# A change to a kernel

A Trainium2 kernel in raw Bass. Each change is traced through the code before it is run; then its result is given, and at the end why.

## The inputs

From the reference program:

~~~python
D_MODEL = 1024
BATCH = 1
SEQ = 256
DEPTH = 2
N_MIXERS = 2
N_EVEN = (DEPTH + 1) // 2
N_ODD = DEPTH // 2
NORM_EPS = 1e-6
RWKV_HEAD_DIM = 64
RWKV_HEADS = D_MODEL // RWKV_HEAD_DIM
LORA_DECAY = 64
LORA_AAA = 64
LORA_MV = 32
LORA_GATE = 160
LNX_EPS = 64e-5
N_SHIFT_MIX = 6
S5_GROUP = 16
S5_GROUPS = D_MODEL // S5_GROUP
S5_STATE = 64
S5_DT_MIN = 1e-3
S5_DT_MAX = 1e-1
S5_EIG_MAX = -1e-4
D_FF = 2816
N_EXPERTS = 8
TOP_K = 2
D_EXPERT = 3584
MOE_BLOCK = 256
kernel_name = 'rwkv7_s5_moe_hybrid'
~~~

The reference program's inputs, by name, type and shape:

~~~text
x: float32 [1, 256, 1024]
norm_mix: float32 [2, 1024]
norm_ffn: float32 [2, 1024]
final_norm: float32 [1024]
rwkv_mu: float32 [1, 6, 1024]
rwkv_w_rkv: float32 [1, 3, 1024, 1024]
rwkv_w0: float32 [1, 1024]
rwkv_w1: float32 [1, 1024, 64]
rwkv_w2: float32 [1, 64, 1024]
rwkv_a0: float32 [1, 1024]
rwkv_a1: float32 [1, 1024, 64]
rwkv_a2: float32 [1, 64, 1024]
rwkv_g1: float32 [1, 1024, 160]
rwkv_g2: float32 [1, 160, 1024]
rwkv_k_k: float32 [1, 1024]
rwkv_k_a: float32 [1, 1024]
rwkv_r_k: float32 [1, 16, 64]
rwkv_lnx_w: float32 [1, 1024]
rwkv_lnx_b: float32 [1, 1024]
rwkv_w_o: float32 [1, 1024, 1024]
rwkv_v0: float32 [0, 1024]
rwkv_v1: float32 [0, 1024, 32]
rwkv_v2: float32 [0, 32, 1024]
s5_lam_re: float32 [1, 64, 64]
s5_lam_im: float32 [1, 64, 64]
s5_log_step: float32 [1, 64]
s5_b_re: float32 [1, 64, 64, 16]
s5_b_im: float32 [1, 64, 64, 16]
s5_c_re: float32 [1, 64, 16, 64]
s5_c_im: float32 [1, 64, 16, 64]
s5_d: float32 [1, 1024]
s5_w_glu: float32 [1, 1024, 2048]
s5_b_glu: float32 [1, 2048]
ffn_gate: float32 [1, 1024, 2816]
ffn_up: float32 [1, 1024, 2816]
ffn_down: float32 [1, 2816, 1024]
moe_router: float32 [1, 1024, 8]
moe_gate: float32 [1, 8, 1024, 3584]
moe_up: float32 [1, 8, 1024, 3584]
moe_down: float32 [1, 8, 3584, 1024]
~~~

## The kernel

This version passes the check below. Parts that the changes do not touch are left out, as marked.

~~~python
from contextlib import ExitStack
import math
import numpy as np
import concourse.bass as bass
from concourse import mybir
F32 = mybir.dt.float32
I32 = mybir.dt.int32
U32 = mybir.dt.uint32
ALU = mybir.AluOpType
ACT = mybir.ActivationFunctionType
F32R = mybir.dt.float32r
AX_X = mybir.AxisListType.X
P = 128
D = 1024
T = 256
KC = D // P
HEADS, HD = 16, 64
FF, FE, NEXP = 2816, 3584, 8
STATES = 64
CH = 64
NORM_EPS, LNX_EPS = 1e-6, 64e-5
DECAY = math.exp(-0.5)
MAGIC = 1.5 * 2.0 ** 23
TWO_PI = 6.283185
# ... lines 25 to 31 stand in the diff
NQ = 4
CHUNKS = T // STEP
FM = FE // P
NP = FM // 2
PAIR_SLOT = (0, 1, 2, 3, 0, 1, 2, 0, 1, 2, 0, 1, 2, 3)
WIDE, NARROW = 3 * D, 2 * D
LEVELS = 6
PARAMS = ["mix0", "mix1", "ffn0", "ffn1", "final", "mu0", "mu1", "mu2", "mu3", "mu4", "mu5", "w0", "a0",
          "k_k", "k_a", "r_k", "ln_w", "ln_b", "s5_d", "glu_a", "glu_b"]
C_ID, C_ONE, C_HEAD, C_M2, C_EYE, C_LVL = 0, 128, 256, 384, 512, 576
# ... lines 42 to 48 left out
SUM = slice(32, 32 + HEADS)
# ... lines 50 to 71 left out
def build(nc, xT, prm_d, con_d, wsq, wffn, wglu, wmoe, lora1_d, lora2_d, s5p_d, s5b_d, s5c_d, rout_d, out_d):
    with ExitStack() as ctx:
        base = 16512
        usable = 229368
        def at(name, shape, dt, off_kb=None, off=None):
            o = base + (int(off_kb * 1024) if off is None else off)
            n = int(np.prod(shape[1:])) * 4
            assert o + n <= usable, (name, o, n)
            return nc.alloc_sbuf_tensor_at(name, shape, dt, offset=o)
        names = {}
        def S(name):
            if name not in names:
# ... lines 84 to 89 stand in the diff
        WLO = at("WLO", [P, 2, WIDE], F32R, 48)
        GLUW = at("GLUW", [P, NGLU, NARROW], F32, 8)
        HT = at("HT", [P, KC, T], F32, 72)
        CON = at("CON", [P, C_END], F32, 80)
        PRM = at("PRM", [P, len(PARAMS) * KC], F32, off=80 * 1024 + C_END * 4)
        NT_OFF = 80 * 1024 + C_END * 4 + len(PARAMS) * KC * 4
        NT = at("NT", [P, T], F32, off=NT_OFF)
        ROUT = at("ROUT", [P, KC, 8], F32, off=NT_OFF + T * 4)
        RG = (NT_OFF + T * 4 + KC * 8 * 4 + 1023) // 1024
# ... lines 99 to 101 left out
        VV = at("VV", [P, KC, T], F32, r(16))
        SG = at("SG", [P, KC, T], F32, r(24))
        AG = at("AG", [P, KC, T], F32, r(32))
        KK = at("KK", [P, KC, T], F32, r(40))
        CS = at("CS", [P, KC, T], F32, r(48))
        WD = at("WD", [P, KC, T], F32, r(56))
        XW = at("XW", [P, KC, T], F32, r(48))
        XA = at("XA", [P, KC, T], F32, r(56))
        XK = at("XK", [P, KC, T], F32, r(64))
# ... lines 111 to 116 stand in the diff
        LORA2 = at("LORA2", [P, 3, D], F32, 57)
        TL = at("TL", [P, T], F32, 69)
        NV = at("NV", [P, T], F32, 69)
        TG = at("TG", [P, 2, T], F32, 70)
        KSQ = at("KSQ", [P, KC, T], F32, r(88))
        KAM = at("KAM", [P, KC, T], F32, r(96))
        T3 = at("T3", [P, KC, T], F32, r(80))
        AR = at("AR", [P, KC, 2, 2, 2, CH], F32, r(64))
        WC = at("WC", [P, KC, 4], F32, off=r(116) * 1024)
# ... lines 126 to 131 left out
        PA = [at(f"PA{n}", [P, 2, 8, 2, CH], F32, o) for n, o in enumerate((48, r(104)))]
# ... lines 133 to 135 left out
        LT = [at(f"LT{n}", [P, NG, 8, CH], F32, r(o)) for n, o in enumerate((56, 16))]
# ... lines 137 to 145 left out
        BD = [at(f"BD{n}", [P, 2, 32, 16], F32, o) for n, o in enumerate((r(0), r(4), r(8)))]
        CD = [at(f"CD{n}", [P, 2, 32, 16], F32, r(o)) for n, o in enumerate((96, 100, 104, 108))]
        BCT = [at(f"BCT{n}", [P, 32, 16], F32, r(o)) for n, o in enumerate((12, 14))]
# ... lines 149 to 152 left out
        BBT = [at(f"BBT{n}", [P, 2, KC, P], F32, r(o)) for n, o in enumerate((80, 104, 96, 56))]
        TAP = [at(f"TAP{n}", [P, 4, STEP, 32], F32, off=80 * 1024 + o * 4) for n, o in enumerate((C_RST, C_M2))]
# ... lines 155 to 176 left out
        EXA = [at(f"EXA{n}", [P, 2, NARROW], F32, o) for n, o in enumerate((r(0), r(16), r(32), 0))]
        EXB = [at(f"EXB{n}", [P, 2, D], F32, o) for n, o in enumerate((r(48), r(100), 16, r(64)))]
        LOA = [at(f"LOA{n}", [P, 2, NARROW], F32R, o) for n, o in enumerate((r(0), r(16), r(32), 0))]
        LOB = [at(f"LOB{n}", [P, 2, D], F32R, o) for n, o in enumerate((r(48), r(100), 16, r(64)))]
        WH = at("WH", [P, 4, WIDE], F32R, 24)
# ... lines 182 to 185 left out
        XTOK = at("XTOK", [P, 2, D], F32, r(72))
# ... lines 187 to 190 left out
        OH = at("OH", [P, D], F32R, r(92))
        OL = at("OL", [P, D], F32R, r(96))
# ... lines 193 to 205 left out
        def prm(name, j=None):
            o = PARAMS.index(name) * KC
            if j is None:
                return PRM[:, o:o + KC].unsqueeze(2).to_broadcast([P, KC, T])
            return PRM[:, o + j:o + j + 1]
        def half(bank, h):
            return PS[:, bank, h * T:(h + 1) * T]
        def flat(ap):
            return ap.rearrange("p a b -> p (a b)")
        def item(n):
            return RING[:, n % NRING, :], S(f"f_in{n % NRING}"), 16 * (n // NRING + 1)
# ... lines 217 to 223 stand in the diff
            return S(f"m{part}_in{slot}"), (b * PAIR_SLOT.count(slot) + turn) * 16
        def slot_before(p):
            return max(x for x in range(p - NP, p) if PAIR_SLOT[x % NP] == PAIR_SLOT[p])
        def after(b, p):
            return (b, p) if p < NP else (b + 1, p - NP)
        ROUNDS = {4: (0, 0), 5: (0, 2), 6: (None, 0), 8: (1, 0), 9: (1, 2), 10: (2, 0), 11: (2, 2), 12: (3, 0), 13: (3, 2)}
        TURNED = (0, 6, 10, 14)
        Y_BANK = (4, 0, 1, 2)
        RG_AT = (None, 0, 2, 1)
        G_BANK = (5, 6, 7, 3)
        W_BANK = (6, 0, 1, 2)
        norm_sum = [half(7, 0)] * 3 + [half(0, 0)] * 2
        halves = (slice(0, KC // 2), slice(KC // 2, KC))
# ... lines 237 to 245 left out
        def _(sp):
            for n, h in enumerate(halves):
# ... lines 248 to 250 left out
            def load(n, src):
                dest, landed, _ = item(n)
                sp.dma_start(dest[:, 0:src.shape[1]], src).then_inc(landed, 16)
            for n in range(NRING):
# ... lines 255 to 259 left out
            for n in range(NRING, NSQ):
                sp.wait_ge(S("used"), n - NRING + 1)
                load(n, wsq[ORDER[n]])
            for t in range(NFFN):
                if t < 2:
                    sp.wait_ge(S("used"), 15)
                else:
                    sp.wait_ge(S("f_alo"), 2 * (t - 1))
                sp.dma_start(FRA[:, t % 2, :], wffn[t][:, 0:NARROW]).then_inc(S(f"fa_in{t % 2}"), 16)
                if t >= 2:
                    sp.wait_ge(S("f_blo"), t - 1)
                sp.dma_start(FRB[:, t % 2, :], wffn[t][:, NARROW:WIDE]).then_inc(S(f"fb_in{t % 2}"), 16)
            sp.wait_ge(S("used"), NSQ + NFFN)
            for t in range(NGLU):
                sp.dma_start(GLUW[:, t, :], wglu[t]).then_inc(glu_in(t)[0], 16)
            def load_a(b, p, ex):
                two = wmoe[bass.ds(ex * FM + 2 * p, 2)].rearrange("e p c -> p e c")
                sp.dma_start(EXA[PAIR_SLOT[p]][:, :, :], two[:, :, 0:NARROW]).then_inc(expert_in("a", b, 2 * p)[0], 16)
            def load_b(b, p, ex):
                two = wmoe[bass.ds(ex * FM + 2 * p, 2)].rearrange("e p c -> p e c")
                sp.dma_start(EXB[PAIR_SLOT[p]][:, :, :], two[:, :, NARROW:WIDE]).then_inc(expert_in("b", b, 2 * p)[0], 16)
            def load_block(b, ex, first=False):
                for p in range(NP + 1):
                    if p < NP:
                        if not first or slot_before(p) >= 0:
# ... lines 285 to 288 left out
                    if p > 0:
                        if not first or slot_before(p - 1) >= 0:
# ... lines 291 to 302 left out
            for n, h in enumerate(halves):
# ... lines 304 to 307 left out
        def _(act):
# ... lines 309 to 313 left out
            for n, h in enumerate(halves):
                act.wait_ge(S(f"x_in{n}"), 16)
                square(0, XX, h)
            root(0)
            def project_out(m, part, dest):
                act.wait_ge(S("used"), 4 * m + part + 1)
                act.activation(flat(dest[:, 2 * part:2 * part + 2, :]), PS[:, part % 2, :], ACT.Copy)\
                   .then_inc(S("sq_out"), 1)
            def sigmoids(dest, name, bank):
# ... lines 323 to 330 stand in the diff
            act.activation(TL[64:128, :], PS[64:128, 2, 0:T], ACT.Copy).then_inc(S("lora_act"), 1)
# ... lines 332 to 340 stand in the diff
            sigmoids(AG, "a0", 4)
            def decays(g):
                pair = slice(2 * g, 2 * g + 2)
                act.wait_ge(S("cs"), 2 * g + 2)
                act.activation(flat(WD[:, pair, :]), flat(CS[:, pair, :]), ACT.Exp, scale=-DECAY).then_inc(S("expd"), 1)
                act.activation(flat(SG[:, pair, :]), flat(SG[:, pair, :]), ACT.Exp, scale=-DECAY).then_inc(S("expd"), 1)
# ... lines 347 to 360 stand in the diff
            for g in range(NG):
                pair = slice(2 * g, 2 * g + 2)
                for n, dest in enumerate((VT, KT, BT)):
                    act.wait_ge(S("t_ps"), 4 * g + n + 1)
                    act.activation(dest[:, pair, :, :].rearrange("p a b c -> p (a b c)"), PS[:, 4 + n, :], ACT.Copy)\
                       .then_inc(S("t_sb"), 1)
                act.wait_ge(S("t_ps"), 4 * g + 4)
                act.activation(PA[g // 2][:, g % 2, :, 1, :], PS[:, 7, :].rearrange("p (a b) -> p a b", b=CH), ACT.Copy)\
                   .then_inc(S("t_sb"), 1)
            for g in range(NG):
                act.wait_ge(S("pv_ps"), g + 1)
                act.activation(PA[g // 2][:, g % 2, :, 0, :], PS[:, g % 2, :].rearrange("p (a b) -> p a b", b=CH), ACT.Copy)\
                   .then_inc(S("pv_sb"), 1)
            for m in range(4 * (LEVELS - 1)):
                act.wait_ge(S("y_ps"), m + 1)
                act.activation(flat(YS[:, m % 4]), PS[:, m % 2, :], ACT.Copy).then_inc(S("y_sb"), 1)
            for g in range(NG):
                act.wait_ge(S("ug_ps"), g + 1)
                act.activation(PA[g // 2][:, g % 2, 0:4, :, :].rearrange("p a b c -> p (a b c)"), PS[:, 0, :], ACT.Copy)\
                   .then_inc(S("ug_act"), 1)
            for c in range(3):
                act.wait_ge(S("c_ps"), c + 1)
                act.activation(flat(SS[:, c]), PS[:, 5 + c, :], ACT.Copy).then_inc(S("s_sb"), 1)
            for g in range(2):
                act.wait_ge(S("yt_ps"), g + 1)
                act.activation(flat(YY[:, 2 * g:2 * g + 2, :]), PS[:, Y_BANK[g], :], ACT.Copy).then_inc(S("yt_act"), 1)
            for g in range(NG):
                pair = slice(2 * g, 2 * g + 2)
# ... lines 389 to 392 left out
            def ffn_hi_a(t, h):
                if h == 0:
                    act.wait_ge(S(f"fa_in{t % 2}"), 16 * (t // 2 + 1))
                cols = slice(h * D, (h + 1) * D)
                act.activation(WHI[:, t % 2, cols], FRA[:, t % 2, cols], ACT.Copy).then_inc(S("f_ahi"), 1)
            def ffn_hi_b(t):
                act.wait_ge(S(f"fb_in{t % 2}"), 16 * (t // 2 + 1))
                act.activation(WHI[:, t % 2, NARROW:WIDE], FRB[:, t % 2, :], ACT.Copy).then_inc(S("f_bhi"), 1)
            for t in range(4):
                act.wait_ge(S("h_out"), t + 1)
                square(1, SQB, slice(2 * t, 2 * t + 2))
            act.wait_ge(S("used"), 16)
# ... lines 405 to 408 left out
            for n in range(4):
                pair = slice(2 * n, 2 * n + 2)
                act.wait_ge(S("n_out"), 8 + 2 * (n + 1))
                act.activation(flat(FH[:, pair, :]), flat(HNF[:, pair, :]), ACT.Copy).then_inc(S("f_hi"), 1)
# ... lines 413 to 421 left out
            def expand(dest, src, m, scale=1.0):
                for h in range(2):
                    own = slice(h * STATES, (h + 1) * STATES)
                    act.activation(dest[own, m, :, 16 * h:16 * h + 16], src[own, m, :, :], ACT.Copy, scale=scale)\
                       .then_inc(S("blk"), 1)
            def turned_back(k, n):
# ... lines 428 to 430 left out
                act.activation(flat(BBT[k][:, n // 2, n % 2 * 4:n % 2 * 4 + 4, :]), PS[:, 3, :], ACT.Copy).then_inc(S("bt_sb"), 1)
            def tap_back(n):
                act.wait_ge(S("bb"), 10)
                act.wait_ge(S("bt_ps"), 4 + n + 1)
                act.activation(TAP[n][:, :, :, :].rearrange("p a b c -> p (a b c)"), PS[:, 3, :], ACT.Copy).then_inc(S("bt_sb"), 1)
            def round_back(t, x):
                if t in ROUNDS:
                    k, n = ROUNDS[t]
                    if k is None:
# ... lines 440 to 442 left out
            def between(t):
# ... lines 444 to 452 left out
                if t in (2, 7, 8, 10):
                    dest, src, ready = {2: (0, 1, 2), 7: (1, 2, 12), 8: (2, 1, 14), 10: (1, 2, 16)}[t]
                    act.wait_ge(S("bb"), ready)
# ... lines 456 to 459 left out
                    for m in range(2):
                        expand(BK[dest], BD[src], m)
# ... lines 462 to 466 left out
                if t in (16, 20):
                    n = (16, 20).index(t)
                    part = slice(NQ * n, NQ * n + NQ)
                    act.wait_ge(S("table"), NQ * (n + 1))
                    for x in (SIN, COS):
                        act.activation(flat(x[:, part, :]), flat(x[:, part, :]), ACT.Sin, scale=TWO_PI).then_inc(S("trig"), 1)
            for t in range(NFFN):
                act.wait_ge(S("f_ps"), t + 1)
                act.activation(FSG[:, t % 2, :], half(t % 3, 0), ACT.Silu).then_inc(S("f_silu"), 1)
                round_back(t, 0)
                if t + 2 < NFFN:
                    ffn_hi_a(t + 2, 0)
                act.wait_ge(S("f_mul"), t + 1)
                act.activation(FHH[:, t % 2, :], FHF[:, t % 2, :], ACT.Copy).then_inc(S("f_hh"), 1)
                if t + 2 < NFFN:
                    ffn_hi_a(t + 2, 1)
                if t + 1 < NFFN:
                    if t >= 1:
                        act.wait_ge(S("used"), NSQ + t)
# ... lines 486 to 488 left out
            for n, h in enumerate(halves):
# ... lines 490 to 495 left out
            def hi_a(b, n):
                act.wait_ge(*expert_in("a", b, n))
                act.activation(WH[:, n % 4, 0:NARROW], EXA[PAIR_SLOT[n // 2]][:, n % 2, :], ACT.Copy).then_inc(S("m_ahi"), 1)
            def hi_b(b, n):
                act.wait_ge(*expert_in("b", b, n))
                act.activation(WH[:, n % 4, NARROW:WIDE], EXB[PAIR_SLOT[n // 2]][:, n % 2, :], ACT.Copy).then_inc(S("m_bhi"), 1)
            for t in range(NGLU):
                act.wait_ge(S("glu_used"), t + 1)
                act.activation(GSG[:, t % 4, :], half(4 + t % 4, 1), ACT.Sigmoid, bias=prm("glu_b", t)).then_inc(S("g_sig"), 1)
                if t < NGLU - 1:
                    act.wait_ge(S("h_out"), 6 + t + 1)
                    square(3, SQG, slice(t, t + 1))
# ... lines 508 to 516 left out
            for b in range(2):
                act.wait_ge(S("xt_ps"), b + 1)
                act.activation(XTOK[:, b, :], flat(PS[:, 1 + 3 * b:3 + 3 * b, :]), ACT.Copy, scale=RT[:, b, 13, 0:1])\
# ... lines 520 to 522 left out
            def gathered(b):
                act.wait_ge(S("xg_ps"), b + 2)
                act.activation(flat(XGH[:, :, :]), flat(PS[:, 5:7, :]), ACT.Copy).then_inc(S("xg_hi"), 1)
# ... lines 526 to 529 left out
            def turned(b, p):
                act.wait_ge(S("ht_ps"), b * NP + p + 1)
                act.activation(flat(MHH[:, :, :]), PS[:, 4, 0:2 * P], ACT.Copy).then_inc(S("m_hh"), 1)
            def step(b, p, first, last):
                fresh = first and p == 0
# ... lines 535 to 539 left out
                if p == 0 and not first:
                    act.wait_ge(S("m_used"), b * NP)
                    act.activation(OH[:, :], flat(PS[:, 2:4, :]), ACT.Copy, scale=GSL[:, 0:1]).then_inc(S("o_hi"), 1)
# ... lines 543 to 550 left out
                if p == 3:
                    act.wait_ge(S("selt_ps"), b + 1)
                    act.activation(SELT[:, :], PS[:, 7, 0:T], ACT.Copy).then_inc(S("selt"), 1)
            def steps(b, first, last):
                for p in range(NP):
                    step(b, p, first, last)
            act.wait_ge(S("xg_ps"), 1)
            act.activation(flat(XGH[:, halves[0], :]), PS[:, 5, :], ACT.Copy).then_inc(S("xg_hi"), 1)
            act.wait_ge(S("xg_ps"), 2)
            act.activation(flat(XGH[:, halves[1], :]), PS[:, 6, :], ACT.Copy).then_inc(S("xg_hi"), 1)
# ... lines 561 to 570 left out
            act.activation(OH[:, :], flat(PS[:, 2:4, :]), ACT.Copy, scale=GSL[:, 0:1]).then_inc(S("o_hi"), 1)
            for n, h in enumerate(halves):
# ... lines 573 to 576 left out
        def _(pe):
            def norm_part(n, sq, part, start, stop, per=1):
                pe.wait_ge(S("sq"), (0, 2, 6, 8, 15)[n] + part + 1)
                for k in range(part * per, part * per + per):
# ... lines 581 to 590 left out
            def products(outs, w, x, ready=None, first=0):
                for h, out in enumerate(outs):
                    for k in range(KC):
                        if ready and h == 0:
                            pe.wait_ge(S(ready), first + k + 1)
                        mm = pe.matmul(out, w[:, h * D + k * P:h * D + (k + 1) * P], x[:, k, :], start=k == 0, stop=k == KC - 1)
                return mm
            def project(m, part, x):
                t = 4 * m + part
                w, landed, value = item(t)
                pe.wait_ge(landed, value)
# ... lines 602 to 609 stand in the diff
                return mm
            def lora_out(rows, bank):
                for j in range(KC):
                    mm = pe.matmul(half(bank + j // 2, j % 2), LORA2[rows, 0, j * P:(j + 1) * P], TL[rows, :],
                                   start=True, stop=True)
                mm.then_inc(S("lora2_mm"), 1)
            for part in range(4):
                project(0, part, XK)
            pe.wait_ge(S("lora_in"), 32)
            pe.wait_ge(S("mixed"), 16)
            lora_in(XW, (0, 64), PS[0:64, 2, 0:T]).then_inc(S("lora_mm"), 1)
            pe.wait_ge(S("mixed"), 24)
            lora_in(XA, (64, 128), PS[64:128, 2, 0:T]).then_inc(S("lora_mm"), 1)
            pe.wait_ge(S("mixed"), 32)
            lora_in(XG, (128, 256), half(3, 0))
# ... lines 625 to 634 stand in the diff
                mm.then_inc(S(done), 1)
            def sums_of_heads(src, bank, done):
                for j in range(KC):
                    mm = pe.matmul(PS[SUM, bank, 0:T], CON[:, C_HSEL + 16 * j:C_HSEL + 16 * j + 16], src[:, j, :],
                                   start=j == 0, stop=j == KC - 1)
                mm.then_inc(S(done), 1)
            def spread(bank, done):
                for j in range(KC):
                    mm = pe.matmul(half(bank + j // 2, j % 2), LORA2[SUM, 2, j * P:(j + 1) * P], NV[SUM, :],
                                   start=True, stop=True)
                mm.then_inc(S(done), 1)
# ... lines 646 to 658 stand in the diff
            project(2, 2, XV)
            project(2, 3, XV)
            rows = (slice(0, CH), slice(CH, P))
            units = [(jj, c2, hh) for jj in range(2) for c2 in range(2) for hh in range(2)]
            def unit_of(jj, c, hh):
                return 4 * jj + c // 2 * 2 + hh
            def local_products(g):
                for n, src in enumerate((AG, KQ)):
                    if g > 0:
                        pe.wait_ge(S("m_sb"), 4 * (g - 1) + 2 * n + 2)
                    for jj in range(2):
                        for c2 in range(2):
                            for odd in range(2):
                                for hh in range(2):
                                    j, c = 2 * g + jj, 2 * c2 + odd
                                    cols = (2 * jj + c2) * P
                                    mm = pe.matmul(PS[rows[odd], 2 * n + hh, cols:cols + P], src[rows[hh], j, c * CH:(c + 1) * CH],
                                                   AR[rows[hh], j, c2, :, 1 - odd, :], start=True, stop=True)
                    mm.then_inc(S("m_ps"), 1)
            def by_token(g):
                for n, src in enumerate((VV, WD, SG)):
                    if g > 0:
                        pe.wait_ge(S("t_sb"), 4 * (g - 1) + n + 1)
                    for jj in range(2):
                        for c2 in range(2):
                            cols = (2 * jj + c2) * P
                            tr = pe.transpose(PS[:, 4 + n, cols:cols + P], src[:, 2 * g + jj, c2 * P:(c2 + 1) * P], ident)
# ... lines 686 to 688 left out
                for jj in range(2):
                    for c2 in range(2):
                        cols = (2 * jj + c2) * P
                        tr = pe.transpose(PS[:, 7, cols:cols + P], flat(AR[:, 2 * g + jj, c2, 0, :, :]), ident)
# ... lines 693 to 758 left out
            def into_states(g):
# ... lines 760 to 764 left out
                for c in range(3):
                    tok, c2 = rows[c % 2], c // 2
                    for jj in range(2):
                        for hh in range(2):
                            j, n, hc = 2 * g + jj, unit_of(jj, c, hh), slice(hh * HD, (hh + 1) * HD)
# ... lines 770 to 779 left out
                for jj in range(2):
                    for c in (1, 2, 3):
                        for hh in range(2):
# ... lines 783 to 786 left out
                            cols = P + (jj if c == 2 else 2 * jj + c // 2) * CH
                            mm = pe.matmul(PS[rows[hh], bank, cols:cols + CH], ug[tok, g % 2, n, 1, :], MB[tok, 1, g, n, :],
# ... lines 789 to 799 left out
            def own_outputs(g, odd):
# ... lines 801 to 811 left out
                for jj in range(2):
                    for c2 in range(2):
                        for hh in range(2):
                            j, c = 2 * g + jj, 2 * c2 + odd
                            n, tok, hc = unit_of(jj, c, hh), rows[odd], slice(hh * HD, (hh + 1) * HD)
# ... lines 817 to 822 left out
            def gates(g):
# ... lines 824 to 827 left out
                for j in (2 * g, 2 * g + 1):
                    out = half(bank, j % 2)
# ... lines 830 to 845 left out
            pe.wait_ge(S("sq_out"), 12)
# ... lines 847 to 884 left out
            def sums_of_pair(g):
                pe.wait_ge(*((S("yt_act"), g + 1) if g < 2 else (S("yt_dve"), g - 1)))
                for j in (2 * g, 2 * g + 1):
                    mm = pe.matmul(half(Y_BANK[g], j % 2), head_ones, YY[:, j, :], start=True, stop=True)
# ... lines 889 to 896 left out
            def spread_pair(g):
                for j in (2 * g, 2 * g + 1):
                    mm = pe.matmul(half(Y_BANK[g], j % 2), LORA2[SUM, 2, j * P:(j + 1) * P], NV[SUM, :], start=True, stop=True)
# ... lines 900 to 910 left out
            for t in range(12, 16):
                w, landed, value = item(t)
                pe.wait_ge(landed, value)
                for h in range(2):
                    for k in range(KC):
# ... lines 916 to 919 left out
                        mm = pe.matmul(half(W_BANK[t - 12], h), w[:, h * D + k * P:h * D + (k + 1) * P], T1[:, k, :],
                                       start=k == 0, stop=k == KC - 1)
                mm.then_inc(S("used"), 1)
# ... lines 923 to 925 left out
            def three(out, w, first, xh, xl, k_count, start, stop, pairs=False):
                mm = None
                for k in range(k_count):
                    if pairs and k % 2 == 0:
                        pe.wait_ge(S("f_lo"), k // 2 + 1)
                    cols = slice(first + k * P, first + (k + 1) * P)
                    wh, wl = WHI[:, w, cols], WLO[:, w, cols]
                    for n, (a, b) in enumerate(((wh, xh(k)), (wh, xl(k)), (wl, xh(k)))):
# ... lines 934 to 936 left out
            def ffn_gate_up(t):
# ... lines 938 to 940 left out
                for h in range(2):
                    if t == 0 and h == 1:
                        pe.wait_ge(S("f_alo"), 2)
                    mm = three(half(t % 3, h), t % 2, h * D, lambda k: FH[:, k, :], lambda k: FL[:, k, :], KC, True, True,
                               t == 0 and h == 0)
                mm.then_inc(S("f_ps"), 1)
            def ffn_down(t):
                pe.wait_ge(S("f_blo"), t + 1)
                pe.wait_ge(S("f_hl"), t + 1)
                for n in range(KC):
                    mm = three(half(4 + n // 2, n % 2), t % 2, NARROW + n * P, lambda k: FHH[:, t % 2, :],
                               lambda k: FHL[:, t % 2, :], 1, t == 0 and n % 2 == 0, True)
                mm.then_inc(S("used"), 1)
            def turn_round(k, n):
# ... lines 955 to 958 left out
                for c in range(4):
                    first = 4 * (n % 2 * 4 + c)
                    tr = pe.transpose(PS[:, 3, c * P:(c + 1) * P], flat(BK[(0, 1, 2, 1)[k]][:, n // 2, first:first + 4, :]), ident)
# ... lines 962 to 972 left out
            def prepare(t, x):
                if t in ROUNDS:
                    k, n = ROUNDS[t]
                    if k is None:
# ... lines 977 to 979 left out
            for t in range(NFFN):
# ... lines 981 to 985 left out
            ffn_down(NFFN - 1)
# ... lines 987 to 989 left out
            strip = lambda q: slice(32 * q, 32 * q + 32)
            def drive(part):
                for cc in range(4):
                    c = 4 * part + cc
                    if part == 0 or cc == 0:
                        pe.wait_ge(S("n_out"), 16 + (c + 1 if part == 0 else KC))
                    for m in range(2):
                        for i in range(STEP):
                            for q in range(NQ):
                                first = m * T + cc * CHUNKS
                                mm = pe.matmul(PS[:, 4 * part + q, first:first + CHUNKS], BBT[STEP - 1 - i][strip(q), m, c, :],
# ... lines 1001 to 1004 left out
            def taps(part):
                for c in range(4 * part, 4 * part + 4):
# ... lines 1007 to 1013 left out
            def read_out(part):
                pe.wait_ge(S("s_prod"), 16 * (part + 1))
                for cc in range(4):
                    c = 4 * part + cc
# ... lines 1018 to 1025 left out
            def glu_part(t, chunks, first):
                for h in range(2):
                    for k in chunks:
                        if t == 0 and h == 0:
                            pe.wait_ge(S("s_y"), k // 2 + 1)
                        mm = pe.matmul(half(4 + t % 4, h), GLUW[:, t, h * D + k * P:h * D + (k + 1) * P], HN[:, k, :],
                                       start=first and h == 0 and k == chunks[0], stop=k == KC - 1, skip_group_check=True)
# ... lines 1033 to 1091 left out
            def gate_up(b, p, turn_of=None):
                pe.wait_ge(S("m_alo"), b * FM + 2 * p + 2)
                for k in range(KC):
# ... lines 1095 to 1098 left out
                    cols = slice(k * T, (k + 1) * T)
                    hi, lo = WH[:, 2 * (p % 2):2 * (p % 2) + 2, cols], LOA[PAIR_SLOT[p]][:, :, cols]
                    for m, (x, w) in enumerate(((XGH, hi), (XGH, lo), (XGL, hi))):
# ... lines 1102 to 1108 left out
            def down(b, p):
                pe.wait_ge(S("m_blo"), b * FM + 2 * p + 2)
                pe.wait_ge(S("m_hl"), b * NP + p + 1)
                for e in range(2):
                    for c in range(2):
                        cols = slice(c * 512, (c + 1) * 512)
                        hi, lo = WH[:, (2 * p + e) % 4, NARROW + c * 512:NARROW + (c + 1) * 512], LOB[PAIR_SLOT[p % NP]][:, e, cols]
                        for m, (x, w) in enumerate(((MHH, hi), (MHH, lo), (MHL, hi))):
# ... lines 1117 to 1136 left out
            def scatter(blocks, part):
                pe.wait_ge(S("o_lo"), blocks)
                if part == 1:
                    pe.wait_ge(S("h_moe"), 2 * blocks + 1)
                for n in range(4 * part, 4 * part + 4):
                    out = half(5 + n // 2 % 2, n % 2)
# ... lines 1143 to 1145 left out
            def block(b, first, last):
                pe.wait_ge(S("xg_lo"), 1 if first else b + 2)
                for p in range(NP):
                    if p > 0:
                        gate_up(b, p, (b, p - 1))
                        if p == 1 and not first:
                            scatter(b, 0)
                        down(b, p - 1)
                        if p == 1 and not first:
                            scatter(b, 1)
                    elif first:
# ... lines 1157 to 1162 left out
                    if p == NP - 2 and not last:
                        if not first:
# ... lines 1165 to 1183 left out
        def _(dve):
# ... lines 1185 to 1187 left out
            def norm(n, gain, dest, between=None, behind=None):
                dve.wait_ge(S("n_sum"), n + 1)
                ts(NT[:, :], norm_sum[n], 1.0 / D, NORM_EPS, ALU.mult, ALU.add).then_inc(S("n_var"), 1)
# ... lines 1191 to 1194 left out
                for j in range(KC):
                    stt(dest[:, j, :], HT[:, j, :], prm(gain, j), NT[:, :], ALU.mult, ALU.mult).then_inc(S("n_out"), 1)
# ... lines 1197 to 1206 left out
            for n, h in enumerate(halves):
                dve.wait_ge(S("n_out"), 4 * n + 4)
                tt(XX[:, h, :], HNP[:, h, 0:T], HNP[:, h, 1:T + 1], ALU.subtract).then_inc(S("xx"), 1)
            def mix(m, dest):
                for j in range(KC):
                    if m == 1 and j % 4 == 0:
                        dve.wait_ge(S("xx"), j // 4 + 1)
                    stt(dest[:, j, :], XX[:, j, :], prm(f"mu{m}", j), HNP[:, j, 1:T + 1], ALU.mult, ALU.add)\
                        .then_inc(S("mixed"), 1)
            def states(g):
                pair = slice(2 * g, 2 * g + 2)
# ... lines 1218 to 1223 left out
            def gated(g):
                pair = slice(2 * g, 2 * g + 2)
                gate = PS[:, G_BANK[g], :].rearrange("p (u t) -> p u t", u=2)
                dve.wait_ge(S("gate_ps"), (2, 3, 4, 1)[g])
                gain = PRM[:, PARAMS.index("ln_w") * KC + 2 * g:PARAMS.index("ln_w") * KC + 2 * g + 2]
                tt(GG[:, pair, :], gate, gain.unsqueeze(2).to_broadcast([P, 2, T]), ALU.mult).then_inc(S("gated"), 1)
                tt(T3[:, pair, :], T3[:, pair, :], gate, ALU.mult).then_inc(S("gated"), 1)
            mix(1, XK)
            mix(3, XW)
            mix(4, XA)
# ... lines 1234 to 1242 stand in the diff
                pair = slice(2 * g, 2 * g + 2)
                dve.tensor_tensor_scan(flat(CS[:, pair, :]), CON[:, C_RST:C_RST + 512], flat(SG[:, pair, :]), 0.0,
# ... lines 1245 to 1250 stand in the diff
            link(stt(flat(KQ[:, :, :]), flat(KAM[:, :, :]), 1.0, flat(KQ[:, :, :]), ALU.add, ALU.mult))
            dve.wait_ge(S("kk_ps"), 1)
# ... lines 1253 to 1261 stand in the diff
            link(tt(flat(AG[:, :, :]), flat(AG[:, :, :]), flat(KK[:, :, :]), ALU.mult))
            dve.wait_ge(S("rk"), 8)
            by_chunk = "p u (c t) -> p (u c) t"
            for g in range(NG):
                pair = slice(2 * g, 2 * g + 2)
                tokens = lambda x: x[:, pair, :].rearrange(by_chunk, t=CH)
                own = lambda x, odd: x[:, pair, :].rearrange("p u (c e t) -> p u c e t", e=2, t=CH)[:, :, :, odd, :]
                last = WC[:, pair, :].rearrange("p u c -> p (u c)").unsqueeze(2).to_broadcast([P, 8, CH])
                dve.wait_ge(S("expd"), 3 * g + 3)
# ... lines 1271 to 1280 left out
            dve.wait_ge(S("kk_ps"), 3)
            dve.wait_ge(S("sq_out"), 12)
# ... lines 1283 to 1286 left out
            dve.wait_ge(S("used"), 12)
            for g in range(NG):
                for n, dest in enumerate((MB, MK)):
                    dve.wait_ge(S("m_ps"), 2 * g + n + 1)
                    for hh in range(2):
                        tt(dest[:, :, g, hh::2, :].rearrange("p k u t -> p u k t"),
# ... lines 1293 to 1306 left out
            for g in range(NG):
                pair = slice(2 * g, 2 * g + 2)
# ... lines 1309 to 1320 left out
            for g in range(NG):
                pair = slice(2 * g, 2 * g + 2)
# ... lines 1323 to 1327 left out
            def scaled(g):
                pair = slice(2 * g, 2 * g + 2)
# ... lines 1330 to 1340 left out
            for g in range(NG):
                pair = slice(2 * g, 2 * g + 2)
# ... lines 1343 to 1347 left out
            for t in range(4):
                dve.wait_ge(S("used"), 12 + t + 1)
                tt(flat(HT[:, 2 * t:2 * t + 2, :]), flat(HT[:, 2 * t:2 * t + 2, :]), PS[:, W_BANK[t], :], ALU.add).then_inc(S("h_out"), 1)
            dve.wait_ge(S("h_out"), 4)
            def ffn_lo_a(t, h):
                dve.wait_ge(S("f_ahi"), 2 * t + h + 1)
                cols = slice(h * D, (h + 1) * D)
                tt(WLO[:, t % 2, cols], FRA[:, t % 2, cols], WHI[:, t % 2, cols].bitcast(F32), ALU.subtract)\
                    .then_inc(S("f_alo"), 1)
            def ffn_lo_b(t):
                dve.wait_ge(S("f_bhi"), t + 1)
                tt(WLO[:, t % 2, NARROW:WIDE], FRB[:, t % 2, :], WHI[:, t % 2, NARROW:WIDE].bitcast(F32), ALU.subtract)\
                    .then_inc(S("f_blo"), 1)
            def input_low(n):
                pair = slice(2 * n, 2 * n + 2)
                dve.wait_ge(S("f_hi"), n + 1)
                tt(flat(FL[:, pair, :]), flat(HNF[:, pair, :]), flat(FH[:, pair, :]).bitcast(F32), ALU.subtract).then_inc(S("f_lo"), 1)
            norm(1, "ffn0", HNF[:, :, :], lambda: ffn_lo_a(0, 0), input_low)
# ... lines 1366 to 1375 left out
            link(ts(q(9), q(3), MAGIC, MAGIC, ALU.add, ALU.subtract))
            tt(q(8), q(3), q(9), ALU.subtract).then_inc(S("p_dve"), 1)
            def parameters():
# ... lines 1379 to 1387 left out
                link(tt(q(14), q(14), q(11), ALU.subtract))
# ... lines 1389 to 1403 left out
                link(tt(q(15), q(15), q(14), ALU.subtract))
# ... lines 1405 to 1408 left out
            def complex_by(dest, src, c_re, c_im):
                u, w = BCT
                for m, op in ((0, ALU.subtract), (1, ALU.add)):
# ... lines 1412 to 1414 left out
                    tt(u[:, :, :], src[:, m], coef(c_re), ALU.mult)
                    link(tt(w[:, :, :], src[:, 1 - m], coef(c_im), ALU.mult))
                    tt(dest[:, m], u[:, :, :], w[:, :, :], op).then_inc(S("bb"), 1)
            def table(n):
                sin, cos = SIN[:, n, :], COS[:, n, :]
                tiles = [(slice(cc * CHUNKS, (cc + 1) * CHUNKS), 16 * (n // NQ) + 4 * cc + n % NQ) for cc in range(4)]
# ... lines 1421 to 1423 left out
                link(ts(cos, cos, MAGIC, None, ALU.subtract))
                for own, j in tiles:
                    stt(SIN[:, n, own], tok, S5T[:, 8, j:j + 1], COS[:, n, own], ALU.mult, ALU.subtract).then_inc(S("t_sin"), 1)
                dve.wait_ge(S("t_sin"), 4 * n + 4)
                link(ts(cos, sin, 0.25, MAGIC, ALU.add, ALU.add))
                link(ts(cos, cos, MAGIC, 0.25, ALU.subtract, ALU.subtract))
                tt(cos, sin, cos, ALU.subtract).then_inc(S("table"), 1)
                dve.wait_ge(S("table"), n + 1)
            def prepare(t):
# ... lines 1433 to 1460 left out
                elif t == 19:
                    dve.wait_ge(S("bt_ps"), 18)
                    for part in range(2):
                        own = MAG[:, NQ * part:NQ * part + NQ, :].rearrange("p q (c n) -> p q c n", c=4)
                        mag = S5T[:, 20, 16 * part:16 * part + 16].rearrange("p (c q) -> p q c", q=NQ)
# ... lines 1466 to 1469 left out
            for t in range(NFFN):
                dve.wait_ge(S("f_silu"), t + 1)
                tt(FHF[:, t % 2, :], FSG[:, t % 2, :], half(t % 3, 1), ALU.mult).then_inc(S("f_mul"), 1)
                if t + 2 < NFFN:
                    ffn_lo_a(t + 2, 0)
                dve.wait_ge(S("f_hh"), t + 1)
                tt(FHL[:, t % 2, :], FHF[:, t % 2, :], FHH[:, t % 2, :].bitcast(F32), ALU.subtract).then_inc(S("f_hl"), 1)
                if t + 2 < NFFN:
                    ffn_lo_a(t + 2, 1)
                if t + 1 < NFFN:
                    ffn_lo_b(t + 1)
                prepare(t)
            dve.wait_ge(S("used"), NSQ + NFFN)
            for n, h in enumerate(halves):
# ... lines 1484 to 1494 left out
            def rotate(n):
# ... lines 1496 to 1499 left out
                tt(SA[:, v, 1, :], SA[:, v, 1, :], SB_[:, v, 0, :], ALU.subtract).then_inc(S("s_rot"), 1)
# ... lines 1501 to 1517 left out
            def lo_a(b, n):
                dve.wait_ge(S("m_ahi"), b * FM + n + 1)
                slot = PAIR_SLOT[n // 2]
                tt(LOA[slot][:, n % 2, :], EXA[slot][:, n % 2, :], WH[:, n % 4, 0:NARROW].bitcast(F32), ALU.subtract)\
                    .then_inc(S("m_alo"), 1)
            def lo_b(b, n):
                dve.wait_ge(S("m_bhi"), b * FM + n + 1)
                slot = PAIR_SLOT[n // 2]
                tt(LOB[slot][:, n % 2, :], EXB[slot][:, n % 2, :], WH[:, n % 4, NARROW:WIDE].bitcast(F32), ALU.subtract)\
                    .then_inc(S("m_blo"), 1)
            for t in range(NGLU):
                dve.wait_ge(S("g_sig"), t + 1)
                stt(GHF[:, t % 4, :], half(4 + t % 4, 0), prm("glu_a", t), GSG[:, t % 4, :], ALU.add, ALU.mult).then_inc(S("g_mul"), 1)
# ... lines 1531 to 1549 left out
            ts(both(12, 1), PS[:, 3, 0:2].rearrange("p (b e) -> p b e", b=2), 1.0 / D, NORM_EPS, ALU.mult, ALU.add)\
# ... lines 1551 to 1559 left out
            link(tt(both(6, 1), RT[:, :, 1, 1:2], both(1, 1), ALU.subtract))
# ... lines 1561 to 1603 left out
            def turned(b, p):
                dve.wait_ge(S("m_hh"), b * NP + p + 1)
                tt(flat(MHL[:, :, :]), PS[:, 4, 0:2 * P], flat(MHH[:, :, :]).bitcast(F32), ALU.subtract).then_inc(S("m_hl"), 1)
            def gathered(b):
                dve.wait_ge(S("xg_hi"), b + 2)
                tt(flat(XGL[:, :, :]), flat(PS[:, 5:7, :]), flat(XGH[:, :, :]).bitcast(F32), ALU.subtract).then_inc(S("xg_lo"), 1)
            def out_low(blocks):
                dve.wait_ge(S("o_hi"), blocks)
                stt(OL[:, :], flat(PS[:, 2:4, :]), GSL[:, 0:1], OH[:, :].bitcast(F32), ALU.mult, ALU.subtract)\
                    .then_inc(S("o_lo"), 1)
            def add(blocks, part):
                h = halves[part]
                dve.wait_ge(S("scat_ps"), 2 * blocks + 1 + part)
                tt(flat(HT[:, h, :]), flat(HT[:, h, :]), flat(PS[:, 5:7, :]), ALU.add).then_inc(S("h_moe"), 1)
            def step(b, p, first, last):
# ... lines 1619 to 1621 left out
                if p == 1 and not first:
# ... lines 1623 to 1626 left out
                if p == 0 and not first:
                    out_low(b)
                if p == 1 and not first:
# ... lines 1630 to 1645 left out
            def steps(b, first, last):
                for p in range(NP):
                    step(b, p, first, last)
                    if p == 5 and first:
# ... lines 1650 to 1652 left out
            tt(flat(XGL[:, halves[0], :]), PS[:, 5, :], flat(XGH[:, halves[0], :]).bitcast(F32), ALU.subtract)\
                .then_inc(S("xg_lo"), 1)
            dve.wait_ge(S("xg_hi"), 2)
            tt(flat(XGL[:, halves[1], :]), PS[:, 6, :], flat(XGH[:, halves[1], :]).bitcast(F32), ALU.subtract)\
# ... lines 1657 to 1672 left out
        def _(pool):
# ... lines 1674 to 1677 left out
            pool.wait_ge(S("used"), 12)
# ... lines 1679 to 1697 left out
            pool.wait_ge(S("used"), NSQ)
# ... lines 1699 to 1701 left out
            pool.wait_ge(S("used"), NSQ + NFFN)
            for n in range(2 * NQ):
# ... lines 1704 to 1712 left out
                tt(PQ[:, q, 0, :], SPC[:, 0, :], SPS[:, 1, :], ALU.subtract).then_inc(S("s_prod"), 1)
                tt(PQ[:, q, 1, :], SPS[:, 0, :], SPC[:, 1, :], ALU.add).then_inc(S("s_prod"), 1)
def kernel(**inputs):
# ... lines 1716 to 1719 left out
    vectors = [g["norm_mix"][0], g["norm_mix"][1], g["norm_ffn"][0], g["norm_ffn"][1], g["final_norm"],
               *g["rwkv_mu"][0], g["rwkv_w0"][0], g["rwkv_a0"][0], g["rwkv_k_k"][0], g["rwkv_k_a"][0],
               g["rwkv_r_k"][0].reshape(D), g["rwkv_lnx_w"][0], g["rwkv_lnx_b"][0], g["s5_d"][0],
               g["s5_b_glu"][0][:D], g["s5_b_glu"][0][D:]]
    def columns(w):
        return w.reshape(KC, P, -1, P).transpose(2, 1, 0, 3).reshape(-1, P, KC * P)
    def ffn_items(gate, up, down):
        return np.concatenate([columns(gate), columns(up), down.reshape(-1, P, D)], axis=2)
    def expert_items(gate, up, down):
        pair = np.stack([columns(gate).reshape(-1, P, KC, P), columns(up).reshape(-1, P, KC, P)], axis=3)
        return np.concatenate([pair.reshape(-1, P, 2 * D), down.reshape(-1, P, D)], axis=2)
# ... lines 1731 to 1733 left out
    lora2 = np.zeros((P, 3, D), np.float32)
    lora2[0:64, 0], lora2[64:128, 0] = g["rwkv_w2"][0], g["rwkv_a2"][0]
    lora2[:, 1], lora2[0:32, 2] = g["rwkv_g2"][0][0:P], g["rwkv_g2"][0][P:]
    lora2[SUM, 2] = np.arange(HEADS)[:, None] == np.arange(D)[None, :] // HD
# ... lines 1738 to 1741 left out
    arrays = {
# ... lines 1743 to 1745 left out
        "wsq": rkvo.reshape(NSQ, 2, P, D).transpose(0, 2, 1, 3).reshape(NSQ, P, 2 * D),
# ... lines 1747 to 1764 left out
    return np.ascontiguousarray(got.transpose(2, 1, 0).reshape(1, T, D))
~~~

## The check

Each version is built for the chip and then run in the instruction-level simulator with its race detector on. The run must end, and the outputs must be finite and agree with the reference within bounds. A version can fail by a data race, a semaphore race, a deadlock, NaN or inf, wrong values, a read of memory that it has not written, or a refusal by the build. The simulator fills memory that was never written with NaN and refuses most reads of bytes that still belong to an earlier tile.

## Change 1, to the kernel above

~~~diff
--- before.py
+++ after.py
@@ -25,7 +25,8 @@
 NSQ = 16
 NFFN = FF // P
 NGLU = 8
-NRING = 6
+NRING = 4
+SPLIT = (4, 5, 6, 7, 8, 9)
 ORDER = (4, 5, 6, 7, 0, 1, 2, 3, *range(8, 16))
 NG = 4
 STEP = 4
@@ -84,6 +85,8 @@
                 names[name] = ctx.enter_context(nc.semaphore(name))
             return names[name]
         RING = at("RING", [P, NRING, NARROW], F32, 0)
+        RLO = at("RLO", [P, NRING, NARROW], F32R, 0)
+        RHI = at("RHI", [P, 2, NARROW], F32R, 32)
         FRA = at("FRA", [P, 2, NARROW], F32, 0)
         FRB = at("FRB", [P, 2, D], F32, 16)
         WHI = at("WHI", [P, 2, WIDE], F32R, 24)
@@ -111,6 +114,10 @@
         XR = at("XR", [P, KC, T], F32, r(72))
         XG = at("XG", [P, KC, T], F32, r(80))
         XV = at("XV", [P, KC, T], F32, r(105))
+        XRH = at("XRH", [P, KC, T], F32R, r(64))
+        XRL = at("XRL", [P, KC, T], F32R, r(72))
+        XVH = at("XVH", [P, KC, T], F32R, r(88))
+        XVL = at("XVL", [P, KC, T], F32R, r(105))
         XX = at("XX", [P, KC, T], F32, r(88))
         HNP = at("HNP", [P, KC, T + 1], F32, r(96))
         LORA1 = at("LORA1", [P, KC, 288], F32, 48)
@@ -217,7 +224,7 @@
         def glu_in(t):
             if t < NRING:
                 return S(f"f_in{t}"), 16 * (len(range(t, NSQ, NRING)) + 1)
-            return S(f"fa_in{t - NRING}"), 16 * (NFFN // 2 + 1)
+            return S(f"fa_in{t % 2}"), 16 * (NFFN // 2 + (t - NRING) // 2 + 1)
         def expert_in(part, b, n):
             slot = PAIR_SLOT[n // 2]
             turn = PAIR_SLOT[:n // 2].count(slot) + 1
@@ -323,8 +330,23 @@
                 for j in range(KC):
                     act.activation(dest[:, j, :], half(bank + j // 2, j % 2), ACT.Sigmoid, bias=prm(name, j))\
                        .then_inc(S("sig"), 1)
+            def weight_high(n):
+                t = SPLIT[n]
+                w, landed, value = item(t)
+                act.wait_ge(landed, value)
+                if n >= 2:
+                    act.wait_ge(S("used"), SPLIT[n - 2] + 1)
+                for h in range(2):
+                    cols = slice(h * D, (h + 1) * D)
+                    act.activation(RHI[:, n % 2, cols], w[:, cols], ACT.Copy).then_inc(S("w_hi"), 1)
+            def input_high(dest, src, ready):
+                act.wait_ge(S("mixed"), ready)
+                for h in halves:
+                    act.activation(flat(dest[:, h, :]), flat(src[:, h, :]), ACT.Copy).then_inc(S("x_hi"), 1)
             for part in range(4):
                 project_out(0, part, KQ)
+            input_high(XRH, XR, 40)
+            weight_high(0)
             act.wait_ge(S("lora_mm"), 1)
             act.activation(TL[0:64, :], PS[0:64, 2, 0:T], ACT.Tanh).then_inc(S("lora_act"), 1)
             act.wait_ge(S("lora_mm"), 2)
@@ -332,9 +354,11 @@
             act.wait_ge(S("lora_mm"), 3)
             act.activation(TG[:, 0, :], half(3, 0), ACT.Sigmoid).then_inc(S("lora_act"), 1)
             act.activation(TG[0:32, 1, :], PS[0:32, 3, T:2 * T], ACT.Sigmoid).then_inc(S("lora_act"), 1)
+            weight_high(1)
             act.wait_ge(S("lora2_mm"), 1)
             sigmoids(SG, "w0", 4)
             project_out(1, 0, RR)
+            weight_high(2)
             act.wait_ge(S("kk"), 1)
             act.activation(flat(KSQ[:, :, :]), flat(KK[:, :, :]), ACT.Square).then_inc(S("kk_act"), 1)
             act.wait_ge(S("lora2_mm"), 2)
@@ -347,14 +371,19 @@
                 act.wait_ge(S("expd"), 3 * g + 2)
                 act.activation(flat(CS[:, pair, :]), flat(CS[:, pair, :]), ACT.Exp, scale=DECAY).then_inc(S("expd"), 1)
             project_out(1, 1, RR)
+            weight_high(3)
             for g in range(2):
                 decays(g)
             act.wait_ge(S("kk"), 2)
             act.activation(NV[SUM, :], NV[SUM, :], ACT.Sqrt).then_inc(S("kk_act"), 1)
+            act.wait_ge(S("kk_ps"), 1)
+            input_high(XVH, XV, 48)
             project_out(1, 2, RR)
+            weight_high(4)
             for g in range(2, 4):
                 decays(g)
             project_out(1, 3, RR)
+            weight_high(5)
             for part in range(4):
                 project_out(2, part, VV)
             act.wait_ge(S("used"), 12)
@@ -602,8 +631,22 @@
                 if t >= 2:
                     pe.wait_ge(S("sq_out"), t - 1)
                 first = {0: 0, 1: 32, 2: 40}[m]
-                products((half(part % 2, 0), half(part % 2, 1)), w, x, "mixed" if part == 0 else None, first)\
+                products((half(part % 2, 0), half(part % 2, 1)), w, x, "mixed" if t == 0 else None, first)\
                     .then_inc(S("used"), 1)
+            def project_split(n, xh, xl, input_at=None):
+                t = SPLIT[n]
+                if t >= 2:
+                    pe.wait_ge(S("sq_out"), t - 1)
+                for h in range(2):
+                    pe.wait_ge(S("w_lo"), 2 * n + h + 1)
+                    for k in range(KC):
+                        if input_at is not None and h == 0 and k % 4 == 0:
+                            pe.wait_ge(S("x_lo"), input_at + k // 4 + 1)
+                        cols = slice(h * D + k * P, h * D + (k + 1) * P)
+                        hi, lo = RHI[:, n % 2, cols], RLO[:, t % NRING, cols]
+                        for m, (w, x) in enumerate(((hi, xh), (lo, xh), (hi, xl))):
+                            mm = pe.matmul(half(t % 2, h), w, x[:, k, :], start=k == 0 and m == 0, stop=k == KC - 1 and m == 2)
+                mm.then_inc(S("used"), 1)
             def lora_in(x, cols, out):
                 for k in range(KC):
                     mm = pe.matmul(out, LORA1[:, k, cols[0]:cols[1]], x[:, k, :], start=k == 0, stop=k == KC - 1)
@@ -625,10 +668,10 @@
             lora_in(XG, (256, 288), PS[0:32, 3, T:2 * T]).then_inc(S("lora_mm"), 1)
             pe.wait_ge(S("lora_act"), 2)
             lora_out(slice(0, 64), 4)
-            project(1, 0, XR)
+            project_split(0, XRH, XRL, 0)
             pe.wait_ge(S("sig"), 8)
             lora_out(slice(64, 128), 4)
-            project(1, 1, XR)
+            project_split(1, XRH, XRL)
             def head_sums(src, bank, done):
                 for j in range(KC):
                     mm = pe.matmul(half(bank + j // 2, j % 2), head_ones, src[:, j, :], start=True, stop=True)
@@ -646,13 +689,13 @@
             pe.wait_ge(S("tables_in"), 16)
             pe.wait_ge(S("kk_act"), 1)
             sums_of_heads(KSQ, 2, "kk_ps")
-            project(1, 2, XR)
+            project_split(2, XRH, XRL)
             pe.wait_ge(S("sig"), 16)
             pe.wait_ge(S("kk"), 3)
             spread(4, "kk_ps")
-            project(1, 3, XR)
-            project(2, 0, XV)
-            project(2, 1, XV)
+            project_split(3, XRH, XRL)
+            project_split(4, XVH, XVL, 2)
+            project_split(5, XVH, XVL)
             pe.wait_ge(S("rk"), 8)
             pe.wait_ge(S("kk"), 4)
             head_sums(T3, 4, "kk_ps")
@@ -1234,9 +1277,24 @@
             mix(5, XG)
             mix(0, XR)
             mix(2, XV)
+            def weight_low(n):
+                t = SPLIT[n]
+                for h in range(2):
+                    cols = slice(h * D, (h + 1) * D)
+                    dve.wait_ge(S("w_hi"), 2 * n + h + 1)
+                    tt(RLO[:, t % NRING, cols], RING[:, t % NRING, cols], RHI[:, n % 2, cols].bitcast(F32), ALU.subtract)\
+                        .then_inc(S("w_lo"), 1)
+            def input_low(dest, src, high, first):
+                for n, h in enumerate(halves):
+                    dve.wait_ge(S("x_hi"), first + n + 1)
+                    tt(flat(dest[:, h, :]), flat(src[:, h, :]), flat(high[:, h, :]).bitcast(F32), ALU.subtract)\
+                        .then_inc(S("x_lo"), 1)
             dve.wait_ge(S("mixed"), 48)
             dve.wait_ge(S("sq_out"), 4)
             tt(KK[:, :, :], KQ[:, :, :], prm("k_k"), ALU.mult).then_inc(S("kk"), 1)
+            input_low(XRL, XR, XRH, 0)
+            weight_low(0)
+            weight_low(1)
             dve.wait_ge(S("tables_in"), 16)
             dve.wait_ge(S("sig"), 8)
             for g in range(NG):
@@ -1245,6 +1303,7 @@
                                        ALU.mult, ALU.add).then_inc(S("cs"), 1)
                 dve.wait_ge(S("cs"), 2 * g + 1)
                 tt(flat(SG[:, pair, :]), flat(CS[:, pair, :]), flat(SG[:, pair, :]), ALU.subtract).then_inc(S("cs"), 1)
+            weight_low(2)
             dve.wait_ge(S("sig"), 16)
             link(stt(KAM[:, :, :], AG[:, :, :], -1.0, prm("k_a"), ALU.add, ALU.mult))
             dve.wait_ge(S("kk"), 1)
@@ -1253,9 +1312,13 @@
             ts(NV[SUM, :], PS[SUM, 2, 0:T], 1e-24, None, ALU.max).then_inc(S("kk"), 1)
             dve.wait_ge(S("kk_act"), 2)
             dve.reciprocal(NV[SUM, :], NV[SUM, :]).then_inc(S("kk"), 1)
+            weight_low(3)
+            input_low(XVL, XV, XVH, 2)
             dve.wait_ge(S("kk_ps"), 2)
             tt(flat(KK[:, :, :]), flat(KK[:, :, :]), banks4, ALU.mult).then_inc(S("kk"), 1)
+            weight_low(4)
             dve.wait_ge(S("sq_out"), 8)
+            weight_low(5)
             for j in range(KC):
                 stt(T3[:, j, :], RR[:, j, :], prm("r_k", j), KQ[:, j, :], ALU.mult, ALU.mult).then_inc(S("rk"), 1)
             dve.wait_ge(S("kk"), 4)
~~~

### Trace

1. Hunks in order.
- Constants: `NRING` goes from 6 to 4, and `SPLIT = (4,...,9)` is new.
- New buffers: `RLO` over `RING` at 0 KB, and `RHI` at 32 KB.
- New views: `XRH` r(64), `XRL` r(72), `XVH` r(88), `XVL` r(105).
- `glu_in`: semaphore names and values for t >= 4.
- Activation queue: `weight_high` (w_hi) and `input_high` (x_hi).
- Tensor queue: `project_split` replaces `project` for tiles 4 to 9 (waits on w_lo, x_lo, sq_out; increments used).
- Vector queue: `weight_low` and `input_low` (w_lo, x_lo).

2. Space. One ring slot is 2048 * 4 = 8 KB. Four slots fill 0 to 32 KB, and `RHI` fills 32 to 48 KB. `LORA1` starts at 48 KB, so there is no overlap. Together they cover the 48 KB that six slots covered. The X views are 8 KB each, at offsets already in use. No total grows.

3. Does ring reuse still protect the data? Load n >= 4 waits for `used` >= n - 3, and item 8 (slot 0) waits for 5, which is the completion of tile 4. Tile 4's matmuls wait for w_lo, which follows w_hi, so both readers of the raw slot have finished. Item 15 waits for 12, the last user of slot 3. `FRA` (0 to 16 KB, slots 0 and 1) and `FRB` (slot 2) wait for `used` 15, which covers tiles 12, 13 and 14. `WHI` from 24 KB follows the Activation wait on `used` 16. This closes.

4. `RHI[:, n % 2]`: n = 2 rewrites half 0 after `used` >= SPLIT[0] + 1 = 5, and n = 5 rewrites half 1 after `used` >= 8. The vector read of that half precedes the w_lo that the tile's matmuls waited for. Ordered.

5. Is `XRH` on `XK` safe? `input_high(XRH, XR, 40)` follows four `project_out(0, part)`, which wait for `used` up to 4, so the reads of XK are complete. `mixed` 40 covers XK, XW, XA, XG and XR. `XRL` overwrites `XR` in place, and x_hi says the Activation read is complete. No later line reads `XR` by name. `AR` (r(64) to r(80)) is written only after the vector wait on `sq_out` 8, hence after `used` 8. Closed.

6. Is `XVH` on `XX` and `KSQ` safe? `act.wait_ge(S("kk_ps"), 1)` follows the tensor read of `KSQ`, and `mixed` 48 follows the last read of `XX`. Closed on printed lines; writers of r(88) in omitted lines are not judged.

7. Can the queues block one another?
- Activation's `weight_high(0)` needs item 4, loaded after `used` 1. `weight_high(1)` follows lora_mm 3, which the tensor queue issues before `project_split(0)`.
- Vector needs w_hi 4 for `weight_low(1)` and then sig 8, which needs lora2_mm 1, also before split 0.
- Middle: split 2 (t = 6) needs w_lo 6 and `sq_out` 5. `weight_high(2)` waits for `used` 5, and `weight_low(2)` sits before sig 16. kk_ps 1 comes from the sums issued before split 2.
- Vector's `input_low(XVL, ...)` needs x_hi 4, given after kk 2 and kk_ps 1.
- Split 4 (t = 8) needs `sq_out` 7, w_lo 10 and x_lo 3 and 4. Activation gives `sq_out` 7 on `used` 7, from split 2.
- Last: `weight_low(5)` needs w_hi 12, given after `used` 8.

No cycle appears.

8. Operands. Every split matmul takes F32R on both sides, as the feed-forward `three` does, and the vector subtraction reads the high part through `bitcast(F32)`. Outputs go to banks t % 2, the same as part % 2. Start falls only on k = 0, m = 0 of each half. For h = 1 it clears the bits of half 0, which is already finished, and the data stay. Legal.

9. Which tiles of projection 2 read `XV`? Split covers t = 8 and 9. The unchanged lines `project(2, 2, XV)` and `project(2, 3, XV)` are t = 10 and 11. `XVL` sits at r(105), the bytes of `XV`. `input_low(XVL, XV, XVH, 2)` stores XV - XVH there. Split 4 waits for x_lo 4 before its products from k = 4 on, and t = 10 and 11 come later on the same queue. They therefore always read the rounding residue instead of the input. The second half of the value channels, 512 to 1023, becomes nearly zero. No race hides here: the order is fixed, and so is the wrong result. The values stay finite.

10. `glu_in` by hand, NFFN // 2 = 11. t = 0 to 3: f_in0 to f_in3, value 16 * 5 = 80; four ring loads gave 64, so this is right. t = 4: fa_in0, 16 * 12 = 192. t = 5: fa_in1, 192. t = 6: fa_in0, 208. t = 7: fa_in1, 208. Before the change t = 6 and 7 had one semaphore each and no sharing.

11. Is t = 6's increment ordered after the wait for t = 4? The issuing loop is `for t in range(NGLU): sp.dma_start(GLUW[:, t, :], wglu[t]).then_inc(glu_in(t)[0], 16)`, with nothing between trips. Both transfers are in flight with fa_in0 at 176. The Trainium skill's DMA page says that up to sixteen engines each post +1, that completion is not FIFO per issuing engine, and that two in-flight transfers sharing a semaphore let a wait for the first pass on the second's increments. A wait for 192 can thus be met by, say, ten increments of t = 4 and six of t = 6. The same holds for fa_in1 with t = 5 and 7. The consumer's wait is in omitted lines, but `glu_in` gives its semaphore and value.

12. Do other printed loads share a semaphore this way? Ring loads are separated by `used`, and feed-forward loads by f_alo and f_blo. `lora_in` is waited for only at 32, its full sum. Thus the GLU sharing is the only partial wait on a shared count, and step 11 stands.

13. Weighing. Two faults are present. The overwritten `XV` is certain but shows only when the finished outputs are compared. The shared fa_in0 and fa_in1 counts are met during the run, when the GLU weights are loaded and awaited, and a race detector that tracks semaphores should stop there first. The forecast is a semaphore race on fa_in0, with wrong values as the runner-up if the detector treats the two loads of one queue as ordered.

Verdict before the run: it fails with a semaphore race (chance of passing: 3 in 100).

### Result

The version read memory that it had not written, or went out of bounds.

~~~text
RuntimeError: Attempt to read data for sbuf tensor XV_75 (id: 32) accessed memory that's potentially conflicting with
  - XVL_79 (line 81, 
~~~

## Trying a fix

Step 9 found this fault: XVL_79 is the tile that `input_low(XVL, XV, XVH, 2)` writes at r(105), and XV_75 is the input that tiles 10 and 11 still read there. The simulator refuses that read before wrong values can appear; the message is cut after "line 81". `XVL` needs other bytes.

~~~diff
--- before.py
+++ after.py
@@ -118,5 +118,5 @@
         XRL = at("XRL", [P, KC, T], F32R, r(72))
         XVH = at("XVH", [P, KC, T], F32R, r(88))
-        XVL = at("XVL", [P, KC, T], F32R, r(105))
+        XVL = at("XVL", [P, KC, T], F32R, r(96))
         XX = at("XX", [P, KC, T], F32, r(88))
         HNP = at("HNP", [P, KC, T + 1], F32, r(96))
@@ -225,5 +225,5 @@
             if t < NRING:
                 return S(f"f_in{t}"), 16 * (len(range(t, NSQ, NRING)) + 1)
-            return S(f"fa_in{t % 2}"), 16 * (NFFN // 2 + (t - NRING) // 2 + 1)
+            return S(("fa_in0", "fa_in1", "fb_in0", "fb_in1")[t - NRING]), 16 * (NFFN // 2 + 1)
         def expert_in(part, b, n):
             slot = PAIR_SLOT[n // 2]
~~~

At r(96) `XVL` follows the last printed read of `KAM` on the vector queue, and `XV` stays whole for tiles 10 and 11. No byte total grows. The second edit cures step 11: the last four GLU loads get one semaphore each, and each of these counted 11 loads, so 192 is right. The risk left is an omitted use of r(96) or r(88) before the split products end, or an omitted use of the counts. Chance of passing: 80 in 100.

The patched version passed the check.

The run confirms that both edits together pass the check (not run on a chip). No run tested the `glu_in` hunk alone, so it rests on step 11's argument. The move to r(96) cures the fault: `XV` keeps its data for `project(2, 2, XV)` and `project(2, 3, XV)`. It gives up no printed overlap and no split tile; tiles 10 and 11 stay unsplit, as in the change. That r(96) and r(88) stay free until the split products end rests partly on left-out lines; the pass speaks for it, but the printed lines alone do not prove it.

## Why change 1 failed

A residue may be written over its source only when no later read needs the source. `XRL` over `XR` meets this rule, since all four tiles of that projection are split; the value projection is split in only two. Before the change no printed line overwrote `XV` ahead of its four `project` calls. By the code's order, a chip would multiply the residue and give finite wrong values (not run).

The trace in hindsight. Step 9 found the cause, but step 13 ranked it wrongly: it "shows only when the finished outputs are compared". That assumed a stale read is seen only through its values. The simulator also refuses most reads through a name whose bytes another tensor has since written, this one among them, so the run stops at that read.

The ranking also fails on time. The reads of `XV` belong to the RWKV projections, long before the GLU loads, which wait for `used` >= `NSQ + NFFN`. So the race could not be met first.

Step 10's counts are right, and step 11 holds by the DMA page of the Trainium skill: two GLU loads in flight share one count, and the increments of the second are ordered neither after the wait for the first nor after the increments that this wait counts. The wait itself stands in left-out lines; only `glu_in`, which names it, is printed. No run showed that race, since execution stopped earlier. By the printed lines the patched version does not have it: t = 4 to 7 take fa_in0, fa_in1, fb_in0 and fb_in1, each once, at 192.

To carry over. When a change writes a derived tensor over its source under a second name, list every later read of the source name, including unchanged calls outside the diff. In this simulator most such reads are refused when they happen, so rank such a read by when it runs, not by the output comparison.
